# A change to a kernel

A Trainium2 kernel in Tile. Each change is traced through the code before it is run; then its result is given, and at the end why.

## The inputs

From the reference program:

~~~python
D_MODEL = 1024
BATCH = 1
SEQ = 1024
DEPTH = 1
EPS = 1e-6
CHUNK = 128
GM_GROUPS = 8
GM_GROUP_DIM = 64
GM_WIDTH = GM_GROUPS * GM_GROUP_DIM
WINDOW = 128
Q_HEADS = 8
KV_HEADS = 2
Q_PER_KV = Q_HEADS // KV_HEADS
HEAD_DIM = 64
ATTN_WIDTH = Q_HEADS * HEAD_DIM
KV_WIDTH = KV_HEADS * HEAD_DIM
REL_BUCKETS = 32
REL_MAX_EXACT = REL_BUCKETS // 2
REL_MAX_DIST = 128
N_GROUPS_MOE = 4
EXPERTS_PER_GROUP = 4
N_EXPERTS = N_GROUPS_MOE * EXPERTS_PER_GROUP
TOP_K = 2
EXPERT_FF = 512
MASK_VALUE = -1e30
SPLIT_SIZES = (GM_WIDTH, GM_WIDTH, ATTN_WIDTH, KV_WIDTH, KV_WIDTH, D_MODEL, D_MODEL)
SPLIT_POINTS = tuple(int(v) for v in np.cumsum(SPLIT_SIZES)[:-1])
IN_WIDTH = int(sum(SPLIT_SIZES))
kernel_name = "hybrid_gmlp_swa_sink_hiermoe_block"
_drawn_inputs = setup_inputs
def setup_inputs(seed: int = 0) -> dict:
    key = jax.random.key(seed)
    ks = jax.random.split(key, 20)
    f32 = jnp.float32
    nrm = lambda k, shape, scale: jax.random.normal(k, shape, f32) * scale
    L = DEPTH
    return {
        "x": jax.random.normal(ks[0], (BATCH, SEQ, D_MODEL), f32),
        "attn_norm_g": 1.0 + nrm(ks[1], (L, D_MODEL), 0.02),
        "w_in": nrm(ks[2], (L, D_MODEL, IN_WIDTH), D_MODEL ** -0.5),
        "gm_v_norm_g": 1.0 + nrm(ks[3], (L, GM_WIDTH), 0.02),
        "gm_w_spatial": nrm(ks[4], (L, GM_GROUPS, CHUNK, CHUNK), CHUNK ** -0.5),
        "gm_b_spatial": 1.0 + nrm(ks[5], (L, GM_GROUPS, CHUNK), 0.02),
        "attn_sinks": nrm(ks[6], (L, Q_HEADS), 0.5),
        "rel_bias": nrm(ks[7], (REL_BUCKETS, Q_HEADS), 0.5),
        "w_proj_a": nrm(ks[8], (L, GM_WIDTH, D_MODEL), GM_WIDTH ** -0.5),
        "w_proj_b": nrm(ks[9], (L, ATTN_WIDTH, D_MODEL), ATTN_WIDTH ** -0.5),
        "w_out": nrm(ks[10], (L, D_MODEL, D_MODEL), D_MODEL ** -0.5),
        "ffn_norm_g": 1.0 + nrm(ks[11], (L, D_MODEL), 0.02),
        "router_group_w": nrm(ks[12], (L, D_MODEL, N_GROUPS_MOE), D_MODEL ** -0.5),
        "router_group_b": nrm(ks[13], (L, N_GROUPS_MOE), 0.01),
        "router_expert_w": nrm(ks[14], (L, N_GROUPS_MOE, D_MODEL, EXPERTS_PER_GROUP), D_MODEL ** -0.5),
        "router_expert_b": nrm(ks[15], (L, N_GROUPS_MOE, EXPERTS_PER_GROUP), 0.01),
        "expert_w_gate": nrm(ks[16], (L, N_EXPERTS, D_MODEL, EXPERT_FF), D_MODEL ** -0.5),
        "expert_w_up": nrm(ks[17], (L, N_EXPERTS, D_MODEL, EXPERT_FF), D_MODEL ** -0.5),
        "expert_w_down": nrm(ks[18], (L, N_EXPERTS, EXPERT_FF, D_MODEL), EXPERT_FF ** -0.5),
        "final_norm_g": 1.0 + nrm(ks[19], (D_MODEL,), 0.02),
    }
def setup_inputs(seed=0):
    import zlib
    import numpy as np
    out = dict(_drawn_inputs(seed))
    spreads = {}
    factors = {'attn_norm_g': 2.819,
     'gm_v_norm_g': 25.859,
     'gm_b_spatial': 14.624,
     'attn_sinks': 49.842,
     'router_group_b': 42.664,
     'router_expert_b': 64.0,
     'final_norm_g': 8.038,
     'ffn_norm_g': 8.0}
    for name, (base, spread) in spreads.items():
        noise = np.random.default_rng([zlib.crc32(name.encode()), seed]).standard_normal(out[name].shape)
        drawn = base * np.exp(spread * noise) if base else spread * noise
        out[name] = __import__('jax').numpy.asarray(drawn.astype(out[name].dtype))
    for name, factor in factors.items():
        out[name] = (out[name] * factor).astype(out[name].dtype)
    return out
~~~

## The kernel

This version passes the check below. Parts that the changes do not touch are left out, as marked.

~~~python
import math
from contextlib import ExitStack
import concourse.bass as bass
import concourse.tile as tile
from concourse import mybir
from concourse._compat import with_exitstack
from concourse.masks import make_identity
F32 = mybir.dt.float32
F32R = mybir.dt.float32r
BF16 = mybir.dt.bfloat16
I32 = mybir.dt.int32
AF = mybir.ActivationFunctionType
# ... lines 13 to 15 left out
DRAM = bass.MemoryType.DRAM
P = 128
H = P // 2
S = 1024
D = 1024
KT = D // P
NT = S // P
HT = 4
HS = HT * P
NH = 8
# ... lines 26 to 28 left out
NE = 16
NGRP = 4
FF = 512
FK = FF // P
EPS = 1e-6
NEG = -1e30
CAP = S
XW = D + 8
NOWHERE = 1 << 20
C_U, C_V, C_Q, C_K, C_VV, C_GA, C_GB = 0, 512, 1024, 1536, 1664, 1792, 2816
RSQRT_C2 = (2.0 ** (-26 / 27), 2.0 ** (-8 / 9), 2.0 ** (-2 / 3))
LATE = (6, 7)
SPLIT_AT = ((0,), (1,), (2,), (3,)), ((4, 5), (6,), (8,), ())
FIRST = 3
WARM = 32
WARM_ROUTE = 20
AHEAD = {("k", 1): (3, 4), ("k", 2): (5,), ("f1", 5): (6, 7), ("f1", 7): (8,), ("y", 0): (9, 10), ("y", 1): (11,)}
AHEAD_0 = {("f1", 7): (3, 4), ("y", 0): (5, 6, 7), ("y", 1): (8, 9, 10, 11)}
# ... lines 47 to 53 stand in the diff
LOAD_AFTER = {
    **{g: (g + 9,) for g in range(4)}, 4: (15, 16), 5: (17, 18, 19), 6: (13,), 7: (), 8: (14,),
    **{g: (g + 11,) for g in range(9, 13)}, 13: (), 14: (),
}
RSQRT_SEED = float(0x5F3759DF) - 2.0**31 - 13 / 27 * 2.0**23
def dram_ap(ap, offset, dims):
    return bass.AP(tensor=ap.tensor, offset=ap.offset + offset, ap=dims)
@with_exitstack
def kernel_body(
    ctx: ExitStack,
    tc: tile.TileContext,
    x: bass.AP,
    attn_norm_g: bass.AP,
    w_in: bass.AP,
    gm_v_norm_g: bass.AP,
    gm_w_spatial: bass.AP,
# ... lines 70 to 85 left out
    c_maskrow: bass.AP,
    c_misc: bass.AP,
    out: bass.AP,
    dbg=None,
):
    nc = tc.nc
    x = x[0]
    out = out[0]
    w_in = w_in[0]
    w_proj_a = w_proj_a[0]
    w_proj_b = w_proj_b[0]
    w_out = w_out[0]
    wg = expert_w_gate[0].rearrange("e d f -> (e d) f")
    wu = expert_w_up[0].rearrange("e d f -> (e d) f")
    wd = expert_w_down[0].rearrange("e f d -> (e f) d")
    dram = ctx.enter_context(tc.tile_pool(name="dram", bufs=1, space=DRAM))
    xs_d = dram.tile([NE * CAP, XW], F32, name="xs_d")
    h_d = dram.tile([S, D], F32, name="h_d")
    bias_d = dram.tile([NH, 384], F32, name="bias_d")
    const = ctx.enter_context(tc.tile_pool(name="const", bufs=1))
    small = ctx.enter_context(tc.tile_pool(name="small", bufs=2))
    rawp = ctx.enter_context(tc.tile_pool(name="rawp", bufs=3))
    ringp = ctx.enter_context(tc.tile_pool(name="ringp", bufs=5))
    t4 = ctx.enter_context(tc.tile_pool(name="t4", bufs=6))
    slots = ctx.enter_context(tc.tile_pool(name="slots", bufs=12))
    ps = ctx.enter_context(tc.tile_pool(name="ps", bufs=1, space=PSUM))
    def tmp4(shape, dt, name):
        t = t4.tile([P, XW], F32, tag="t4", name=name)
        n = math.prod(shape[1:])
        v = t[0 : shape[0], 0:n]
        if dt != F32:
            v = v.bitcast(dt)
        if len(shape) > 2:
            names = " ".join("abc"[: len(shape) - 1])
            v = v.rearrange(
                f"p ({names}) -> p {names}", **dict(zip("abc", shape[1:]))
            )
        return v
# ... lines 124 to 132 left out
    def ps_sc(name):
        return ps.tile([P, 512], F32, tag="sc", bufs=2, name=name)
    ident = const.tile([P, P], F32, name="ident")
    make_identity(nc, ident)
    def split_hi_lo(hi, lo, src, scale=None):
        if scale is None:
            nc.scalar.activation(hi, src, AF.Copy)
            nc.vector.tensor_tensor(lo, src, hi, ALU.subtract)
        else:
            nc.scalar.activation(hi, src, AF.Copy, scale=scale)
            nc.vector.scalar_tensor_tensor(lo, src, scale, hi, ALU.mult, ALU.subtract)
    def granule(name, srcs, lo=nc.vector):
# ... lines 145 to 148 left out
        nc.scalar.activation(w[:, 0, :], raw, AF.Copy)
# ... lines 150 to 159 left out
    def rsqrt_steps(dst, src, n, name):
        y = small.tile([P, n], I32, tag=f"rs_y{n}", name=f"{name}_y")
        yield nc.vector.tensor_scalar(y, src.bitcast(I32), -0.5, RSQRT_SEED, ALU.mult, ALU.add)
        z = y[:].bitcast(F32)
        for i, c2 in enumerate(RSQRT_C2):
            t = small.tile([P, n], F32, tag=f"rs_t{n}", name=f"{name}_t{i}")
# ... lines 166 to 171 left out
            if i < 2:
                nxt = small.tile([P, n], F32, tag=f"rs_n{n}_{name[0:2]}", name=f"{name}_n{i}")[:]
# ... lines 174 to 179 left out
    def first_row(p):
        if p == len(first_rows_of):
            first_rows_of.append(
# ... lines 183 to 188 left out
    class Granules:
# ... lines 190 to 192 left out
        def srcs(self, g):
            p, k = divmod(g, 12)
            if k < KT:
                rows = bass.ds(first_row(p) + k * P, P)
                return [(lambda r: r[:, 0:FF], wg[rows, :]), (lambda r: r[:, FF : 2 * FF], wu[rows, :])]
            return [(lambda r: r, wd[bass.ds(first_row(p) // 2 + (k - KT) * P, P), :])]
        def load(self, g):
# ... lines 200 to 204 left out
            elif at == "t4":
                raw = tmp4([P, 1024], F32, f"raw_e{g}")
            elif at == "early":
                raw = early[0][:, 1, :]
# ... lines 209 to 214 left out
        def take(self, g):
# ... lines 216 to 220 left out
            self.split_tiles.append(w)
        def fill(self, g, pool_lo=(), later=None):
            w, k = self.split_tiles[g], g % 12
            raw, hi, low = self.raw[g], w[:, 0, :], w[:, 1, :]
            if k < KT:
                f = g2T[:, k : k + 1]
                nc.scalar.activation(hi, raw, AF.Copy, scale=f)
                def lo():
                    nc.vector.scalar_tensor_tensor(low, raw, f, hi, ALU.mult, ALU.subtract)
            else:
                nc.scalar.activation(hi, raw, AF.Copy)
# ... lines 232 to 234 left out
            if later is None:
                lo()
            else:
                later.append(lo)
        def split(self, g, *args, **kw):
            while len(self.split_tiles) <= g:
                self.take(len(self.split_tiles))
            self.fill(g, *args, **kw)
# ... lines 243 to 245 left out
    early = []
    lows = []
    region = ExitStack()
    def load_consts():
        nc.sync.dma_start(sinks, attn_sinks[0].partition_broadcast(P))
# ... lines 251 to 267 left out
    def setup_consts():
        nc.vector.tensor_tensor(rw, rw, g2T[:, :, None].to_broadcast([P, KT, 20]), ALU.mult)
        nc.gpsimd.memset(ones_b, 1.0)
        nc.gpsimd.affine_select(
            out=up_b, in_=ones_b, compare_op=ALU.is_gt, fill=0.0, base=0,
            pattern=[[1, P]], channel_multiplier=-1,
        )
        nc.gpsimd.memset(ecum, 0.0)
        nc.gpsimd.iota(ids, pattern=[[P, NT]], base=0, channel_multiplier=1)
# ... lines 277 to 281 left out
        slot = tmp4([P, P], I32, "slot")
        nc.gpsimd.iota(slot, pattern=[[1, P]], base=0, channel_multiplier=0)
        nc.vector.tensor_copy(islot, slot)
    nsinks = const.tile([P, NH], F32, name="nsinks")
    sinks = const.tile([P, NH], F32, name="sinks")
# ... lines 287 to 296 left out
    ids = const.tile([P, NT], I32, name="ids")
# ... lines 298 to 307 left out
    moe = None
    with ExitStack() as dctx:
        dense = dctx.enter_context(tc.tile_pool(name="dense", bufs=1))
        t2_pool.append(dense)
        k2 = [dense.tile([P, 5 * P], F32R, name=f"k2{g}") for g in range(2)]
        klo = dense.tile([P, 5 * P], F32R, name="klo")
        vt = dense.tile([P, 5, 2, P], F32R, name="vt")
        bias = dense.tile([P, NH, 2 * P], F32, name="bias")
        def setup_bias():
            rb = small.tile([32, NH], F32, tag="rb", bufs=1, name="rb")
            nc.scalar.dma_start(rb, rel_bias)
            bk = tmp4([32, 384], F32, "bk")
            nc.scalar.dma_start(bk, c_bucket)
            mrow = tmp4([NH, 384], F32, "mrow")
            nc.scalar.dma_start(mrow, c_maskrow.partition_broadcast(NH))
            pb = ps_sc("ps_bias")
            nc.tensor.matmul(pb[0:NH, 0:384], rb, bk, start=True, stop=True)
            nc.vector.tensor_tensor(mrow, pb[0:NH, 0:384], mrow, ALU.add)
# ... lines 326 to 356 stand in the diff
                w = tmp4([P, 4, P], F32, f"ws{hh}_{hf}")
                nc.scalar.dma_start(
                    w, gm_w_spatial[0, 4 * hh : 4 * hh + 4].rearrange("g t s -> t g s")
                )
                nc.gpsimd.affine_select(
                    out=w, in_=w, compare_op=ALU.is_ge, fill=0.0, base=0,
                    pattern=[[0, 4], [-1, P]], channel_multiplier=1,
                )
                pt = ps_tp(f"ps_ws{hh}_{hf}")
                for g in range(4):
                    nc.tensor.transpose(pt[:, g * P : (g + 1) * P], w[:, g, :], ident)
                sl = slice(4 * hh, 4 * hh + 4)
                split_hi_lo(
                    wsT[:, 0, sl, :].rearrange("p g t -> p (g t)"),
                    wsT[:, 1, sl, :].rearrange("p g t -> p (g t)"), pt,
                )
            return wsT
        def load_gB(src, name):
            g = tmp4([P, D], F32, name)
# ... lines 376 to 403 left out
        def normed_rows(hf):
# ... lines 405 to 409 left out
            def load(i):
                xts[i] = tmp4([P, D], F32, f"x_{n0 + i}")
                return nc.sync.dma_start(xts[i], x[(n0 + i) * P : (n0 + i + 1) * P, :])
            def rstd_steps(i):
                n = n0 + i
                xns[i] = tmp4([P, D], F32, f"xn_{n}")
                ssq = small.tile([P, 1], F32, tag="ssq", name=f"n1_{n}_ssq")
                nc.scalar.activation(xns[i], xts[i], AF.Square, accum_out=ssq)
                ms = small.tile([P, 1], F32, tag="ms", name=f"n1_{n}_ms")
                yield nc.vector.tensor_scalar(ms, ssq, 1.0 / D, EPS, ALU.mult, ALU.add)
                rstds[i] = small.tile([P, 1], F32, tag="rstd", name=f"n1_{n}_rstd")
                yield from rsqrt_steps(rstds[i][:], ms[:], 1, f"n1_{n}")
            def scale(i, gB1):
                nc.vector.scalar_tensor_tensor(xns[i], xts[i], rstds[i], gB1, ALU.mult, ALU.mult)
# ... lines 424 to 434 left out
            return xh, load, rstd_steps, scale, transposed
        def load_gmg(hf):
            gmg = tmp4([P, GM], F32, f"gmg_{hf}")
            nc.scalar.dma_start(gmg, gm_v_norm_g[0].partition_broadcast(P))
            return gmg
        def gmlp_v(hf, xh, gmg):
# ... lines 441 to 452 left out
            def normed(i):
                gv = tmp2(f"gv_{hf}_{i}")
                acts.append(nc.scalar.activation(gv, accs[i], AF.Gelu_apprx_tanh))
                st = small.tile([P, 6], F32, tag="bst", name=f"bst_{hf}_{i}")
                yield nc.vector.bn_stats(st, gv)
                mv = small.tile([P, 2], F32, tag="mv", name=f"mv_{hf}_{i}")
                yield nc.vector.bn_aggr(mv, st)
                ve = small.tile([P, 1], F32, tag="ve", name=f"ve_{hf}_{i}")
                yield nc.vector.tensor_scalar(ve, mv[:, 1:2], EPS, None, ALU.add)
                rs = small.tile([P, 1], F32, tag="lnrs", name=f"lnrs_{hf}_{i}")
                yield from rsqrt_steps(rs[:], ve[:], 1, f"ln_{hf}_{i}")
                nc.vector.scalar_tensor_tensor(gv, gv, mv[:, 0:1], gmg, ALU.subtract, ALU.mult)
                split_hi_lo(vln[0][:, i, :], vln[1][:, i, :], gv, scale=rs[:, 0:1])
# ... lines 466 to 469 left out
        def first_input():
# ... lines 471 to 475 left out
            ):
                keep_warm(ps_sc, WARM)
                xh, load, rstd_steps, scale, transposed = normed_rows(0)
# ... lines 479 to 481 left out
                def split_v(j, lo):
                    gs.append(row_granule("gv_0_", w_in, C_V, j, lo))
                run(rstd_steps(0))
                scale(0, gB1)
                split_v(0, nc.vector)
                load(1)
                run(rstd_steps(1))
# ... lines 489 to 493 left out
                scale(1, gB1)
# ... lines 495 to 501 left out
                run(rstd_steps(2))
                scale(2, gB1)
                after = load(3)
                run(normed(0))
                for i in range(1, HT):
# ... lines 507 to 511 left out
                    if i == 1:
                        run(rstd_steps(3))
                        scale(3, gB1)
# ... lines 515 to 520 left out
        def second_input():
            xh, load, rstd_steps, scale, transposed = normed_rows(1)
            load(0)
            gB1 = load_gB(attn_norm_g[0], "gB1_1")
            for i in range(HT):
                run(rstd_steps(i))
                scale(i, gB1)
                if i + 1 < HT:
                    load(i + 1)
                transposed(i)
            return xh, load_gmg(1)
        def second_v(xh, gmg):
            gs = row_granules("gv_1_", w_in, C_V)
            vln, products, normed, acts = gmlp_v(1, xh, gmg)
            for i in range(HT):
                for j in range(4):
                    products(i, gs, j)
                run(normed(i))
            return xh, vln, None
        def half(hf, xh, vln, act):
            t0 = hf * HT
            halves = [slice(0, HD), slice(HD, P)]
            tiles = [slice(i * P, (i + 1) * P) for i in range(HT)]
            rs = setup_bias() if hf == 0 else None
            qS = [slot8([P, 4, HS], F32R, f"qS{g}_{hf}") for g in range(2)]
            if hf > 0:
                for t in (*k2, klo):
                    nc.scalar.activation(t[:, 0:P], t[:, 4 * P : 5 * P], AF.Copy)
                nc.scalar.activation(vt[:, 0], vt[:, 4], AF.Copy)
            with tc.issue_after(act.ins) if act else ExitStack():
                w = col_granule(f"k_{hf}", C_K)
            acc = ps_mm(f"ps_k_{hf}")
            proj_T(acc, w, xh)
            for g in range(2):
                gp = halves[g]
                nc.scalar.activation(k2[g][gp, P : 5 * P], acc[gp], AF.Copy)
                nc.vector.tensor_tensor(
                    klo[gp, P : 5 * P], acc[gp], k2[g][gp, P : 5 * P], ALU.subtract
                )
                nc.scalar.activation(k2[g][halves[1 - g], P : 5 * P], acc[gp], AF.Copy)
            w = col_granule(f"v_{hf}", C_VV)
            acc = ps_mm(f"ps_v_{hf}")
            proj_T(acc, w, xh)
            vT = tmp2(f"vT_{hf}")
            nc.scalar.activation(vT, acc, AF.Copy)
# ... lines 566 to 573 left out
                    )
            for c in range(4):
                raw_cols = [
                    (lambda r, g=g: r[:].rearrange("p (k g d) -> p k g d", g=2, d=HD)[:, :, g, :],
                     w_in[:, C_Q + (4 * g + c) * HD : C_Q + (4 * g + c + 1) * HD].rearrange(
                         "(k p) d -> p k d", p=P))
                    for g in range(2)
                ]
                w = granule(f"q{c}_{hf}", raw_cols)[:].rearrange("p s (k c) -> p s k c", c=P)
                acc = ps_mm(f"ps_q{c}_{hf}")
                proj_T(acc, w, xh)
                if c == 0:
                    values()
                for g in range(2):
                    split_hi_lo(
                        qS[g][halves[g], c, :], qS[g][halves[1 - g], c, :], acc[halves[g]],
                        scale=HD ** -0.5,
                    )
            if hf == 0:
                reverse_bias(rs)
                setup_consts()
            wsT = setup_ws(hf)
            sv = slot8([P, HT, GM], F32, f"sv_{hf}")
            for g2 in range(NG // 2):
                pp = ps_mm(f"ps_sv_{hf}_{g2}")
                for j in range(2):
                    g = 2 * g2 + j
                    dsl = slice(g * HD, (g + 1) * HD)
                    mm3(
                        pp[:, j * 256 : (j + 1) * 256], wsT[:, 0, g, :], wsT[:, 1, g, :],
                        vln[0][:, :, dsl], vln[1][:, :, dsl], True, True,
                    )
                for j in range(2):
                    g = 2 * g2 + j
                    nc.scalar.activation(
                        sv[:, :, g * HD : (g + 1) * HD],
                        pp[:, j * 256 : (j + 1) * 256].rearrange("p (c d) -> p c d", d=HD),
                        AF.Identity, bias=bsT[:, g : g + 1],
                    )
# ... lines 613 to 630 left out
            def attn_probs(i, g):
# ... lines 632 to 637 left out
                sc = tmp4([P, 4, 2 * P], F32, f"sc_{n}_{g}")
                nm = small.tile([P, 4], F32, tag="nm", name=f"nm_{n}_{g}")
                den = small.tile([P, 4], F32, tag="den", name=f"den_{n}_{g}")
                for j in range(2):
                    pp = ps_sc(f"ps_s_{n}_{g}_{j}")
# ... lines 643 to 646 left out
                    for c2 in range(2):
                        c = 2 * j + c2
                        h = 4 * g + c
                        nc.vector.tensor_tensor_reduce(
                            out=sc[:, c, 0:kw], in0=pp[:, c2 * 256 : c2 * 256 + kw],
                            in1=bias[:, h, b0 : b0 + kw], scale=-1.0, scalar=nsinks[:, h : h + 1],
                            op0=ALU.add, op1=ALU.min, accum_out=nm[:, c : c + 1],
                        )
                        nc.scalar.activation(
                            sc[:, c, 0:kw], sc[:, c, 0:kw], AF.Exp, bias=nm[:, c : c + 1], scale=-1.0,
                            accum_out=den[:, c : c + 1],
                        )
                es = small.tile([P, 4], F32, tag="es", name=f"es_{n}_{g}")
                nc.vector.tensor_tensor(es, nm, sinks[:, 4 * g : 4 * g + 4], ALU.add)
                nc.scalar.activation(es, es, AF.Exp)
                nc.vector.tensor_tensor(den, den, es, ALU.add)
                rden = small.tile([P, 4], F32, tag="rden", name=f"rden_{n}_{g}")
# ... lines 664 to 669 left out
            def attn_values(i, g, sc):
# ... lines 671 to 674 left out
                for kb in range(nk):
# ... lines 676 to 680 left out
                    pT = tmp4([P, 2, 512], F32R, f"pT_{n}_{g}_{kb}")
# ... lines 682 to 688 left out
                b = tmp4([P, 4, P], F32, f"b_{n}_{g}")[gp]
                pv = pv[:].rearrange("p (c t) -> p c t", t=P)
                nc.scalar.activation(b, pv[other], AF.Copy)
                nc.vector.tensor_tensor(b, pv[gp], b, ALU.add)
                split_hi_lo(bT[0][gp, :, tiles[i]], bT[1][gp, :, tiles[i]], b)
            def gate(br, j, c_gate):
# ... lines 695 to 698 left out
                return th, nc.scalar.activation(th, acc, AF.Tanh, scale=0.5)
# ... lines 700 to 722 left out
            for j in range(KT):
                live.append((*chains[j], attn_probs(*chains[j])))
# ... lines 725 to 737 left out
            for j in range(KT):
                if j + 1 < KT:
                    ths.append(gate("b", j + 1, C_GB)[0])
# ... lines 741 to 747 left out
                for i in range(HT):
                    split_hi_lo(ms[i][:, 0, j, :], ms[i][:, 1, j, :], dst[:, tiles[i]], scale=0.5)
            if hf == 1:
                nonlocal moe
                dctx.close()
                moe = ctx.enter_context(tc.tile_pool(name="moe", bufs=2))
                t2_pool.append(moe)
# ... lines 755 to 758 left out
            ssq = small.tile([P, 2, HT], F32, tag="ssq4", name=f"ssq4_{hf}")
            lg = small.tile([P, 2, HT, 20], F32, tag="lg", bufs=1, name=f"lg_{hf}")
            for nh in range(2):
                gs = row_granules(f"wo{nh}_{hf}_", w_out, nh * 512)
                if hf == 1 and nh == 0:
                    early.append(slot8([P, 2, D], F32, "early"))
                    for g in range(9):
                        granules.load(g)
                for i in range(HT):
# ... lines 768 to 783 left out
                    pl = logits(t0 + i, nh, h, ssq[:, nh, i : i + 1])
# ... lines 785 to 789 left out
                    else:
                        first = routed[i]
                        steps = route(
                            t0 + first, [hs[t // 2][:, t % 2, :] for t in range(first, i + 1)],
                            ssq[:, :, first : i + 1], lg[:, :, first : i + 1, :], pl,
                        )
                        if last and i == HT - 2:
                            while next(steps) != t0 + first:
                                pass
                            waiting = steps
                        else:
                            both = [waiting, steps] if last and i == HT - 1 else [steps]
# ... lines 802 to 806 left out
        def logits(n, nh, h, ssq):
            junk = tmp2(f"junk_{n}_{nh}")
            nc.scalar.activation(junk, h, AF.Square, accum_out=ssq)
# ... lines 810 to 813 left out
            nc.scalar.activation(hT, pt, AF.Copy)
            pl = ps_sc(f"ps_l_{n}_{nh}")
# ... lines 816 to 821 left out
        def small_tile(shape, tag, n):
            return small.tile([P, *shape], F32, tag=tag, name=f"{tag}_{n}")
        def take_turns(*chains):
            chains = list(chains)
            while chains:
                for c in list(chains):
                    if next(c, chains) is chains:
# ... lines 829 to 831 left out
        def first_max(mx, oh, vals, name):
# ... lines 833 to 835 left out
            t = small.tile(full, F32, tag=f"ft_{tag}", name=f"ft_{name}")
            r = small.tile(full[:-1], F32, tag=f"fr_{tag}", name=f"fr_{name}")
            d = desc4[(slice(None),) + (None,) * (len(full) - 2) + (slice(None),)].to_broadcast(full)
            yield nc.vector.tensor_reduce(mx, vals, AX.X, ALU.max)
            yield nc.vector.tensor_tensor(t, vals, mx[wide].to_broadcast(full), ALU.is_ge)
            yield nc.vector.tensor_tensor(t, t, d, ALU.mult)
            yield nc.vector.tensor_reduce(r, t, AX.X, ALU.max)
            yield nc.vector.tensor_tensor(oh, t, r[wide].to_broadcast(full), ALU.is_equal)
# ... lines 844 to 852 left out
        def route(n, hs, ssq, lg, pl):
            T = len(hs)
            if n == LATE[0]:
                xearly.append(early[0][:, 0, :])
                nc.gpsimd.dma_start(xearly[0], xs_d[0:P, 0:D])
            for i, h in enumerate(hs):
                nc.scalar.dma_start(h_d[(n + i) * P : (n + i + 1) * P, :], h)
            ms = small_tile([T], "ms2", n)
            yield nc.vector.tensor_tensor(ms, ssq[:, 0, :], ssq[:, 1, :], ALU.add)
            yield nc.vector.tensor_scalar(ms, ms, 1.0 / D, EPS, ALU.mult, ALU.add)
            rstd = small_tile([T], "rstd2", n)
            yield from rsqrt_steps(rstd[:], ms[:], T, f"n2_{n}")
            if n == LATE[-1]:
                for i, parts in enumerate(late):
                    place(i, *parts)
                keep_warm(ps_mm, WARM_ROUTE)
            rows = []
            for i, h in enumerate(hs):
                row, r = tmp4([P, XW], F32, f"row_{n + i}"), rstd[:, i : i + 1]
                rows.append(row)
                if n + i in LATE:
                    hl = slot8([P, 2, D], F32R, f"hl_{n + i}")
                    nc.scalar.activation(hl[:, 0, :], h, AF.Copy, scale=r)
                nc.scalar.activation(row[:, 0:D], h, AF.Copy, scale=r)
                if n + i in LATE:
                    oh = small.tile([P, P], F32R, tag="place", name=f"place_{n}")
                    late.append((hl, oh))
                    for nh in range(2):
                        cs = slice(nh * 512, (nh + 1) * 512)
                        nc.gpsimd.tensor_tensor(hl[:, 1, cs], row[:, cs], hl[:, 0, cs], ALU.subtract)
                nc.gpsimd.tensor_copy(row[:, D + 4 : D + 5].bitcast(I32), ids[:, n + i : n + i + 1])
                nc.gpsimd.memset(row[:, D + 5 : XW], 0.0)
# ... lines 885 to 887 left out
            for i in range(T):
                r = rstd[:, i : i + 1]
# ... lines 890 to 905 left out
            eb = small.tile([P, T, NE], BF16, tag="eb", name=f"eb_{n}")
            pr = ps_sc(f"ps_r_{n}")
            if n in LATE:
                mine = small_tile([1], "mine", n)
            if n == NT - 1:
                counts.append(ps_sc("ps_cnt")[:, 0:NE])
# ... lines 912 to 914 left out
            def expert_onehot(j, oh):
                nc.vector.tensor_tensor(
                    eoh[:, j].rearrange("p t (g e) -> p (t g) e", e=4), oh,
                    gohw[:, :, None].to_broadcast([P, 4 * T, 4]), ALU.mult,
                )
            def ranks():
# ... lines 921 to 925 left out
                for i in range(T):
                    o = pr[:, i * NE : (i + 1) * NE]
# ... lines 928 to 931 left out
                if n == NT - 1:
# ... lines 933 to 937 left out
                for i in range(T if n < NT - 1 else 0):
                    yield nc.vector.tensor_tensor(ecum, ecum, eb[:, i, :], ALU.add)
            def weights():
                yield nc.vector.tensor_tensor(
                    ge, gl, gm[:, :, None].to_broadcast([P, T, 4]), ALU.subtract
# ... lines 943 to 957 left out
            cw = small_tile([2, T, NE], "cw", n)
            si = small.tile([P, 2, T], I32, tag="si", name=f"si_{n}")
            def places():
                nc.vector.tensor_tensor(
                    rk, pr[:, 0 : T * NE].rearrange("p (t e) -> p t e", e=NE),
                    ebase[:, None, :].to_broadcast([P, T, NE]), ALU.add,
# ... lines 964 to 974 left out
            def row_weights():
# ... lines 976 to 978 left out
                for j in range(2):
                    yield nc.vector.tensor_tensor(
                        cw[:, j], eoh[:, j], w[:, j, :, None].to_broadcast([P, T, NE]), ALU.mult
                    )
                yield nc.vector.tensor_tensor(cw[:, 0], cw[:, 0], cw[:, 1], ALU.add)
                for i in range(T):
                    yield nc.vector.tensor_reduce(
                        rows[i][:, D : D + 4], cw[:, 0, i].rearrange("p (g e) -> p e g", e=4),
# ... lines 987 to 989 left out
            for i in range(T):
                for j in range(2):
                    put = nc.gpsimd.indirect_dma_start(
                        out=xs_d[:],
                        out_offset=bass.IndirectOffsetOnAxis(ap=si[:, j, i : i + 1], axis=0),
                        in_=rows[i], in_offset=None,
                    )
                    for before in puts:
                        tc.declare_no_dep(
                            put.ins, before.ins, reason="every queue row is written once"
                        )
                    puts.append(put)
        def clear_queues(j):
            if j == 0:
                zero = tmp4([P, XW], F32, "zero")
                nc.gpsimd.memset(zero, 0.0)
                nc.gpsimd.memset(zero[:, D + 4 : D + 5].bitcast(I32), NOWHERE)
                zeros.append(zero)
# ... lines 1008 to 1015 left out
        one = small.tile([P, 1], F32, tag="one", bufs=1, name="one")
        nc.gpsimd.memset(one, 1.0)
        nc.scalar.activation(one, one, AF.Square)
# ... lines 1019 to 1026 left out
    def order_experts():
# ... lines 1028 to 1030 left out
        def row_tile(shape, tag, n):
            return small.tile([P, *shape], F32, tag=tag, name=f"{tag}_{n}")
        def inner(v):
            return v[:, None, :].to_broadcast([P, NE, NE])
        def outer(v):
            return v[:, :, None].to_broadcast([P, NE, NE])
# ... lines 1037 to 1044 left out
        at = square_tile("at")
        nc.vector.tensor_tensor(at, inner(rank), outer(rank_at), ALU.is_equal)
        base = row_tile([NE], "cw", "base")
        nc.vector.tensor_tensor(big, at, inner(ebase), ALU.mult)
        nc.vector.tensor_reduce(base, big, AX.X, ALU.add)
        nc.vector.tensor_copy(base_i, base)
# ... lines 1051 to 1057 left out
        place_tables(slice(2, NE), base)
        yield
    def place_tables(ps, base):
        n = ps.stop - ps.start
        cn = cnt[:, ps]
        st = small.tile([P, n], F32, tag="el2", name=f"st_{n}")
        nc.vector.tensor_scalar(st, cn, float(-P), 0.0, ALU.add, ALU.max)
        nc.vector.tensor_tensor(start_i[:, ps], st, base[:, ps], ALU.add)
        dup = small.tile([P, n], F32, tag="oh1", name=f"dup_{n}")
        nc.vector.tensor_scalar(dup, cn, float(P - 1), None, ALU.add)
        up = small.tile([P, n], I32, tag="oh2", name=f"up_{n}")
# ... lines 1069 to 1071 left out
        for rows, to in ((iota_p, dup_i), (iota_h, dup2_i)):
            far = small.tile([P, n], F32, tag="oh2", name=f"far_{n}")
            nc.vector.tensor_scalar(far, dup, rows, float(NOWHERE), ALU.is_gt, ALU.mult)
            nc.vector.tensor_copy(to[:, ps], far)
    def load_x(src, name, tag="t4", **kw):
        if tag == "t4":
            xt = tmp4([P, XW], F32, f"xt_{name}")
# ... lines 1079 to 1084 left out
    def transpose_x(xt, name, first=4, meta_src=None, xT=None):
        if xT is None:
            xT = slot8([P, 2, KT, P], F32R, f"xT_{name}")
        meta = moe.tile([P, 8], F32, tag="meta", bufs=4, name=f"meta_{name}")
        if meta_src is None:
            nc.gpsimd.tensor_copy(meta, xt[:, D:XW])
        else:
            nc.sync.dma_start(meta, meta_src)
        pts = []
        for q in range(2):
# ... lines 1095 to 1099 left out
            pts.append(pt[:].rearrange("p (k t) -> p k t", t=P))
        pieces = [(0, first), (first, 4), (4, 8)] if first < 4 else [(0, 4), (4, 8)]
        for k0, k1 in pieces:
            split_hi_lo(
                xT[:, 0, k0:k1, :], xT[:, 1, k0:k1, :], pts[k0 // 4][:, k0 % 4 : k0 % 4 + k1 - k0, :]
            )
        return xT, meta
    def gate_up_of(xT, e, accs):
# ... lines 1108 to 1111 left out
        def gate_up(f, k):
            fs = slice(f * 256, (f + 1) * 256)
            mm3(
                accs[f], xT[:, 0, k, :], xT[:, 1, k, :], gu[k][:, 0, :, fs], gu[k][:, 1, :, fs],
# ... lines 1116 to 1118 left out
    def expert_tile(
        xT, meta, e, dup, name, at=None, keep=False, bank=ps_mm, bank_T=ps_sc, accs=None, done=0
    ):
        at = at or (lambda step: None)
# ... lines 1123 to 1125 left out
        gate_up = gate_up_of(xT, e, accs)
# ... lines 1127 to 1151 left out
        at(("f1", 5))
# ... lines 1153 to 1156 left out
        cw, parts = moe.tile([P, 1], F32, tag="cw", name=f"cw_{name}"), small.tile([P, 4], F32, tag="es")
        nc.vector.tensor_tensor_reduce(
            out=parts, in0=meta[:, 0:4], in1=own[:, e, :], scale=1.0, scalar=0.0,
            op0=ALU.mult, op1=ALU.add, accum_out=cw,
        )
        at(("f1", 7))
        ys = [bank(f"ps_y_{name}_{nh}") for nh in range(2)]
        def down(k):
# ... lines 1165 to 1167 left out
            for nh, i in order:
                a, b = ((0, 0), (0, 1), (1, 0))[i]
                nc.tensor.matmul(
                    ys[nh], hT[:, a, k, :], dn[k][:, b, nh * 512 : (nh + 1) * 512],
# ... lines 1172 to 1181 left out
        idx = meta[:, 4:5].bitcast(I32)
        if keep:
            return ys, cw
        yt = moe.tile([P, XW], F32, tag="yt", bufs=1, name=f"yt_{name}")[:, 0:D]
        nc.scalar.activation(yt[:, 0:512], ys[0], AF.Copy, scale=cw)
        nc.vector.tensor_scalar(yt[:, 512:D], ys[1], cw, None, ALU.mult)
        if dup is not None:
# ... lines 1189 to 1197 left out
    def last_rows(e):
# ... lines 1199 to 1203 left out
        meta = moe.tile([P, 8], F32, tag="meta2", bufs=1, name=f"meta2_{e}")
        for part in (slice(0, H), slice(H, P)):
            nc.sync.dma_start(meta[part], xs_d[bass.ds(start + H, H), D:XW], cond=n > P)
        xt = tmp4([P, XW], F32, f"xt_{e}l")
# ... lines 1208 to 1210 left out
        return n, xt, meta
    def half_tile(xt, xT, meta, e, name, fill):
# ... lines 1213 to 1219 left out
        xT = xT[:, 0]
        ptk = pt[:].rearrange("p (k t) -> p k t", t=H)
        for ks in (slice(0, 2), slice(2, KT)):
            split_hi_lo(xT[:, ks, hi], xT[:, ks, lo], ptk[:, ks, :])
        fill(0)
        cw = moe.tile([P, 1], F32, tag="cw", name=f"cw_{name}")
        parts = small.tile([P, 4], F32, tag="es", name=f"own_{name}")
        nc.vector.tensor_tensor_reduce(
            out=parts, in0=meta[:, 0:4], in1=own[:, e, :], scale=1.0, scalar=0.0,
            op0=ALU.mult, op1=ALU.add, accum_out=cw,
        )
        idx = moe.tile([P, 1], I32, tag="idx", name=f"idx_{name}")
        nc.gpsimd.tensor_tensor(idx, meta[:, 4:5].bitcast(I32), dup2_i[:, e : e + 1], ALU.add)
        hT = moe.tile([P, 2, FK, P], F32R, tag="hT", bufs=1, name=f"hT_{name}")[:, 0]
        accs = [ps_sc(f"ps_gu_{name}_{f}") for f in range(2)]
        def gate_up(f, k):
            for b in range(2):
                nc.tensor.matmul(
                    accs[f], xT[:, k, :], gu[k][:, b, :, f * 256 : (f + 1) * 256],
                    start=k + b == 0, stop=k == KT - 1 and b == 1,
                )
        def hidden(f):
            low = tmp2(f"low_{name}_{f}")[hi]
            nc.scalar.activation(low, accs[f][lo], AF.Copy)
# ... lines 1244 to 1257 left out
        def down(k):
            for nh in range(2):
                for b in range(2):
                    nc.tensor.matmul(
                        ys[nh], hT[:, k, :], dn[k][:, b, nh * 512 : (nh + 1) * 512],
# ... lines 1263 to 1272 left out
        fill(1)
        ys = [ps_sc(f"ps_y_{name}_{nh}") for nh in range(2)]
# ... lines 1275 to 1279 left out
        for nh in range(2):
            cs = slice(nh * 512, (nh + 1) * 512)
            low = tmp2(f"ylow_{name}_{nh}")[hi]
            nc.scalar.activation(low, ys[nh][lo], AF.Copy, scale=cw[lo])
            nc.vector.scalar_tensor_tensor(yt[:, cs], ys[nh][hi], cw[hi], low, ALU.mult, ALU.add)
# ... lines 1285 to 1288 left out
    def more_tiles(e, n, xlast, mlast, fill, first):
        banks = {"bank": ps_sc, "bank_T": ps_tp}
        xT = slot8([P, 2, KT, P], F32R, f"xT_{e}l")
        for g in first:
            granules.take(g)
        for t in (xT[:, :, 0, :], *(granules.split_tiles[g] for g in first)):
            nc.vector.tensor_copy(t[0:1, 1, 0:1], g2T[0:1, 0:1])
        def last_tile(name):
            with tc.If((n - 1) % P < H) as few:
                half_tile(xlast, xT, mlast, e, f"{name}h", fill)
            with few.Else():
                xl, ml = transpose_x(xlast, f"{name}l", 4, None, xT)
                fill(0)
                def beside(step):
                    if step == ("f1", 7):
                        fill(1)
                expert_tile(xl, ml, e, dup_i[:, e : e + 1], f"{name}l", beside, **banks)
        with tc.If(n > P) as more:
            with tc.If(n <= 2 * P) as two:
                last_tile(f"{e}")
            with two.Else():
                with tc.For_i(1, (n - 1) // P, 1) as j:
# ... lines 1311 to 1314 left out
                    xm, mm = transpose_x(
                        load_x(xs_d[bass.ds(startm, P), :], f"{e}m", "yt"), f"{e}m", xT=xT
                    )
                    expert_tile(xm, mm, e, None, f"{e}m", **banks)
                last_tile(f"{e}n")
        with more.Else():
            fill(0)
            fill(1)
# ... lines 1323 to 1327 left out
    xT, meta = transpose_x(xearly[0], "0", 2, xs_d[0:P, D:XW])
# ... lines 1329 to 1336 left out
    for e in range(NE - 1):
        accs = [ps_mm(f"ps_gu_{e}_{f}") for f in range(2)]
        gate_up = gate_up_of(xT, e, accs)
        first = range(12 * e + 12, 12 * e + 12 + (FIRST if e else 0))
        def fill(k):
            gate_up(0, k)
            gate_up(1, k)
            if k == 0:
                for g in first:
                    granules.fill(g)
        more_tiles(e, n, *lasts, fill, first)
# ... lines 1348 to 1350 left out
        def ahead(step):
            if e == 0 and step in ORDER_AT:
                next(ordering)
            if step == ("k", 0):
                got["n"] = last_rows(e + 1)
            if step == ("f1", 7):
                got["x"] = transpose_x(xnext, f"{e + 1}")
            for j in (AHEAD_0, AHEAD_1, AHEAD)[min(e, 2)].get(step, ()):
                if 12 * (e + 1) + j < 12 * NE:
                    granules.split(12 * (e + 1) + j, POOL_LO if e + 2 < NE else ())
            if step == ("y", 0) and e + 2 < NE:
                got["next"] = first_rows(e + 2)
        expert_tile(xT, meta, e, None, f"{e}", ahead, accs=accs, done=2)
        n, *lasts = got["n"]
        xT, meta = got["x"]
# ... lines 1366 to 1368 left out
    fgB, junk = fj[:, 0, :], fj[:, 1, :]
    nc.sync.dma_start(fgB, final_norm_g.partition_broadcast(P))
    def token_rows(meta, dup, name, tag="raw"):
        idx = meta[:, 4:5].bitcast(I32)
        if dup is not None:
# ... lines 1374 to 1387 left out
    def rstd_steps(rstd, ssq, n, name):
        yield nc.vector.tensor_scalar(ssq, ssq, 1.0 / D, EPS, ALU.mult, ALU.add)
        yield from rsqrt_steps(rstd[:], ssq[:], n, f"n3_{name}")
    def final_rstd(ssq, n, name):
        rstd = small.tile([P, n], F32, tag="rstdf", name=f"rstdf_{name}")
        for _ in rstd_steps(rstd, ssq, n, name):
            pass
        return rstd
    def final_scale(row, rstd, g):
        nc.vector.scalar_tensor_tensor(row, row, rstd, g, ALU.mult, ALU.mult)
    def add_rows(ys, cw, rows, name):
        ssq = small.tile([P, 2], F32, tag="nm", name=f"ssqf_{name}")
        for nh in range(2):
            cs = slice(nh * 512, (nh + 1) * 512)
            nc.vector.scalar_tensor_tensor(rows[:, cs], ys[nh], cw, rows[:, cs], ALU.mult, ALU.add)
            nc.scalar.activation(junk[:, cs], rows[:, cs], AF.Square, accum_out=ssq[:, nh : nh + 1])
        return ssq
    puts = []
    def put(rows, idx):
        p = nc.gpsimd.indirect_dma_start(
            out=out, out_offset=bass.IndirectOffsetOnAxis(ap=idx, axis=0),
            in_=rows, in_offset=None, bounds_check=S - 1, oob_is_err=False,
        )
        for before in puts:
            tc.declare_no_dep(p.ins, before.ins, reason="an expert has a token once")
        puts.append(p)
    def finish(rows, ssq, idx, name, also=()):
        lo, hi = slice(0, 512), slice(512, D)
        nc.gpsimd.tensor_tensor(rows[:, hi], rows[:, hi], fgB[:, hi], ALU.mult)
        for other in also:
            put(*other)
        nc.vector.tensor_tensor(ssq[:, 0:1], ssq[:, 0:1], ssq[:, 1:2], ALU.add)
        rstd = final_rstd(ssq[:, 0:1], 1, name)
        final_scale(rows[:, lo], rstd, fgB[:, lo])
        nc.scalar.activation(rows[:, hi], rows[:, hi], AF.Copy, scale=rstd)
        put(rows, idx)
    rows, idx = token_rows(meta, None, f"{e}")
    hb = []
    for m in range(NT):
        if m < 3:
            h = rawp.tile([P, 1024], F32, tag="raw", name=f"hb_{m}")[:]
        else:
# ... lines 1430 to 1492 stand in the diff
        next(pieces)
        rows_l, idx_l = token_rows(ml, dup_i[:, e : e + 1], f"{e}l")
        def beside(step):
            if step in BESIDE:
                next(pieces)
        ys_l, cw_l = expert_tile(xl, ml, e, None, f"{e}l", beside, True, *other)
        finish(
            rows_l, add_rows(ys_l, cw_l, rows_l, f"{e}l"), idx_l, f"{e}l", [(rows, idx)]
        )
        with tc.If(n > 2 * P):
            with tc.For_i(1, (n - 1) // P, 1) as j:
                startm = nc.s_assert_within(
                    j * P + first_row(e), 0, NE * CAP - P,
                    skip_runtime_bounds_check_because="1 <= j < (n - 1) // P <= 7",
                )
                xm, mm = transpose_x(load_x(xs_d[bass.ds(startm, P), :], f"{e}m", "s8"), f"{e}m")
                rows_m, idx_m = token_rows(mm, None, f"{e}m", "s8")
                ys_m, cw_m = expert_tile(xm, mm, e, None, f"{e}m", None, True, *other)
                finish(rows_m, add_rows(ys_m, cw_m, rows_m, f"{e}m"), idx_m, f"{e}m")
    with tc.If(n <= P):
        for _ in all_rows(ys, cw, rows, f"{e}b"):
            pass
        put(rows, idx)
# ... lines 1516 to 1538 left out
def kernel(**inputs):
# ... lines 1540 to 1547 left out
    for name in _INS + _CONSTS:
        a = _np.ascontiguousarray(inputs[name] if name in inputs else consts[name])
        arrays[f"in_{name}_dram"] = a
        args.append(nc.dram_tensor(f"in_{name}_dram", a.shape, _mybir.dt.from_np(a.dtype), kind="ExternalInput").ap())
    for i, (shape, dtype) in enumerate(_OUTS):
        dt = _mybir.dt.from_np(_np.dtype(dtype))
        args.append(nc.dram_tensor(f"out_{i}_dram", shape, dt, kind="ExternalOutput").ap())
# ... lines 1555 to 1559 left out
~~~

## The check

Each version is built for the chip and then run in the instruction-level simulator with its race detector on. The run must end, and the outputs must be finite and agree with the reference within bounds. A version can fail by a data race, a semaphore race, a deadlock, NaN or inf, wrong values, a read of memory that it has not written, or a refusal by the build. The simulator fills memory that was never written with NaN and refuses most reads of bytes that still belong to an earlier tile. Tile gives a tile its slot at its first write; tiles of one tag take their slots in the order in which the code first writes them, while other ready work may be reordered; a deadlock over slots is found when the kernel is built.

## Change 1, to the kernel above

~~~diff
--- before.py
+++ after.py
@@ -47,7 +47,7 @@
 AHEAD_1 = {('f1', 5): (3, 4), ('f1', 7): (5, 6), ('y', 0): (7, 8, 9), ('y', 1): (10, 11)}
 RANK_AT = [0, 1, 8, 9, 7, 10, 6, 11, 5, 12, 4, 13, 3, 14, 15, 2]
 ORDER_AT = {("f1", 5), ("y", 2)}
-BESIDE = {("k", 0), ("k", 2), ("f1", 5), ("f1", 7), ("y", 0), ("y", 1), ("y", 2)}
+BESIDE = {("k", 1), ("k", 2), ("k", 3), ("f1", 5), ("f1", 7), ("y", 0), ("y", 1)}
 POOL_LO = (8, 9, 10, 11)
 RAW_FIRST = ("t4",) * 4 + ("raw", "raw", "yt", "hT", "early") + ("t4",) * 4 + ("yt", "early")
 RAW_NEXT = ("raw",) * 2 + ("t4",) * 4 + ("rawp",) * 3
@@ -326,31 +326,13 @@
             nc.scalar.dma_start(bias_d, mrow)
             rs = []
             for hh in range(2):
-                r = tmp4([P, 4, 2 * P], F32, f"r{hh}")
                 nc.scalar.dma_start(
-                    r, dram_ap(bias_d[:], hh * 4 * 384, [[1, P], [384, 4], [1, 2 * P]])
-                )
-                rs.append(r)
+                    bias[:, 4 * hh : 4 * hh + 4, :],
+                    dram_ap(bias_d[:], hh * 4 * 384 + P - 1, [[-1, P], [384, 4], [1, 2 * P]])
+                )
             return rs
         def reverse_bias(rs):
             nc.gpsimd.tensor_scalar(nsinks, sinks, -1.0, None, ALU.mult)
-            anti = tmp4([P, P], F32, "anti")
-            nc.gpsimd.memset(anti, 0.0)
-            nc.gpsimd.affine_select(
-                out=anti, in_=anti, compare_op=ALU.not_equal, fill=1.0,
-                base=-(P - 1), pattern=[[1, P]], channel_multiplier=1,
-            )
-            for hh, r in enumerate(rs):
-                for j in range(2):
-                    pr = ps_sc(f"ps_rev{hh}{j}")
-                    nc.tensor.matmul(
-                        pr, anti, r[:, 2 * j : 2 * j + 2, :].rearrange("p a b -> p (a b)"),
-                        start=True, stop=True,
-                    )
-                    nc.scalar.activation(
-                        bias[:, 4 * hh + 2 * j : 4 * hh + 2 * j + 2, :].rearrange("p a b -> p (a b)"),
-                        pr, AF.Copy,
-                    )
         def setup_ws(hf):
             wsT = slot8([P, 2, NG, P], F32R, f"wsT_{hf}")
             for hh in range(2):
@@ -1430,63 +1412,59 @@
             h = tmp4([P, D], F32, f"hb_{m}")
         nc.sync.dma_start(h, h_d[m * P : (m + 1) * P, :])
         hb.append(h)
-    groups = [small.tile([P, n], F32, tag="ssq4", name=f"ssqf_{n}") for n in (3, 6)]
-    def place_of(m):
-        return (0, m) if m < 3 else (1, m - 3)
+    ssqs = [small.tile([P, 5 - g], F32, tag="ssq4", name=f"ssqf_{g}") for g in range(2)]
     def squares(m):
-        g, i = place_of(m)
-        nc.scalar.activation(junk, hb[m], AF.Square, accum_out=groups[g][:, i : i + 1])
-    rstd = []
-    def scale(m):
-        g, i = place_of(NT if m is None else m)
-        row, r = rows if m is None else hb[m], rstd[g][:, i : i + 1]
-        if m in (1, 7, None):
-            nc.scalar.activation(row, row, AF.Copy, scale=r)
-            nc.gpsimd.tensor_tensor(row, row, fgB, ALU.mult)
-        else:
-            final_scale(row, r, fgB)
-        if m is not None:
-            nc.sync.dma_start(out[m * P : (m + 1) * P, :], row)
+        nc.scalar.activation(junk, hb[m], AF.Square, accum_out=ssqs[m // 4][:, m % 4 : m % 4 + 1])
     def all_rows(ys, cw, rows, name):
+        rstd = []
+        def scale(m):
+            row, r = (rows, rstd[0][:, 4:5]) if m is None else (hb[m], rstd[m // 4][:, m % 4 : m % 4 + 1])
+            if m in (1, 3, 7, None):
+                nc.scalar.activation(row, row, AF.Copy, scale=r)
+                nc.gpsimd.tensor_tensor(row, row, fgB, ALU.mult)
+            else:
+                final_scale(row, r, fgB)
+            if m is not None:
+                nc.sync.dma_start(out[m * P : (m + 1) * P, :], row)
         squares(4)
+        ssq = add_rows(ys, cw, rows, name)
+        nc.vector.tensor_tensor(ssqs[0][:, 4:5], ssq[:, 0:1], ssq[:, 1:2], ALU.add)
         squares(5)
+        squares(6)
+        yield
+        rstd.append(final_rstd(ssqs[0], 5, f"{name}0"))
         yield
         scale(0)
         scale(1)
-        squares(6)
+        squares(7)
         yield
         scale(2)
-        ssq = add_rows(ys, cw, rows, name)
-        nc.vector.tensor_tensor(groups[1][:, 5:6], ssq[:, 0:1], ssq[:, 1:2], ALU.add)
-        squares(7)
-        yield
-        rstd[1:] = [small.tile([P, 6], F32, tag="rstdf", name=f"rstdf_{name}1")]
-        steps = rstd_steps(rstd[1], groups[1], 6, f"{name}1")
+        rstd.append(small.tile([P, 4], F32, tag="rstdf", name=f"rstdf_{name}1"))
+        steps = rstd_steps(rstd[1], ssqs[1], 4, f"{name}1")
         for _ in range(6):
             next(steps)
         yield
+        scale(3)
         for _ in steps:
             pass
+        yield
+        scale(4)
         scale(7)
         yield
-        scale(3)
-        scale(4)
+        scale(5)
+        scale(6)
         yield
         scale(None)
-        scale(5)
         yield
-        scale(6)
-        yield
-    def early(step):
+    def early_squares(step):
         if step == ("y", 1):
             squares(0)
             squares(1)
         elif step == ("y", 2):
             squares(2)
-            rstd.append(final_rstd(groups[0], 3, "0"))
             squares(3)
     other = ps_sc, ps_tp
-    ys, cw = expert_tile(xT, meta, e, None, f"{e}", early, keep=True)
+    ys, cw = expert_tile(xT, meta, e, None, f"{e}", early_squares, keep=True)
     with tc.If(n > P):
         xl, ml = transpose_x(lasts[0], f"{e}l", 1)
         pieces = all_rows(ys, cw, rows, f"{e}a")
~~~

### Trace

1. The diff, in order.
 - `BESIDE`: still seven steps, now `("k",1) ("k",2) ("k",3) ("f1",5) ("f1",7) ("y",0) ("y",1)`.
 - `setup_bias`: the two t4 tiles `r0`, `r1` go; two DMAs on the scalar queue write `bias[:, 4hh:4hh+4, :]` directly from `bias_d` with a partition step of -1. `rs` stays empty.
 - `reverse_bias`: `anti`, four `sc` banks, four matmuls and four copies go; `nsinks` stays.
 - Tail: `groups` (3 and 6 columns) becomes `ssqs` (5 and 4), tag `ssq4`; `rstd` and `scale` move into `all_rows`; the pieces are reordered; `early` is renamed `early_squares`.

2. Bias index. The old load gave r[p, h, c] = bias_d[h, p + c]. The fill in `anti` falls where -(127) + k + m = 0, so row m of the product was r[127 - m], or bias_d[h, 127 - m + c]. The new source starts at `hh * 4 * 384 + P - 1` and steps -1: partition 0, c = 0 reads column 127; partition 64, c = 10 reads 73; partition 127, c = 0 reads column 0; partition 0, c = 255 reads 382. The largest address, for hh = 1 and its fourth head, is 1536 + 1152 + 382 = 3070, below 8 * 384 = 3072. The smallest is 0. The values are identical and in bounds.

3. Are the operands of that DMA legal? The source dims are [128, 4, 256] and the destination slice is [128, 4, 256], both F32, so there is no cast. The destination takes its partitions from dim 0, one row each, and its last dim is contiguous. The negative step is only on the DRAM side. The Trainium skill (DMA: Bandwidth & Descriptors) requires the partition to come from dim 0 on an SBUF side, and a source may repeat elements. It states no sign rule for a DRAM step. Whether the builder bounds a negative step correctly cannot be settled from the printed code; some risk remains. Descriptor count is 128 * 4 = 512 runs of 1 KiB over 16 engines, far below 65,535.

4. Who orders the read of `bias_d`? `nc.scalar.dma_start(bias_d, mrow)` writes the whole DRAM tile and the new loads read it. Queue order would not order them, but `bias_d` is a tile of the `dram` pool, so the dependency gets a completion wait, as the old loads from the same tile did. `bias` is `dense.tile`, bufs 1, first written by these DMAs; the two halves 0:4 and 4:8 cover all eight heads. The reader, `in1=bias[:, h, b0 : b0 + kw]`, is reached after them and is a tracked read.

5. Removed work. No semaphore was written by hand, so no wait disappears except the generated ones for the removed accesses. `rs = setup_bias()` is `[]`, and `reverse_bias(rs)` uses only `sinks`. Three t4 first writes and four uses of the two `sc` banks disappear; this can only shorten those rotations. Nothing printed reads `r0` or `anti`.

6. Do the pieces run to the end? New yields: (1) after `squares(6)`, (2) after `final_rstd`, (3) after `squares(7)`, (4) after six `next(steps)`, (5) after the remaining steps, (6) after `scale(7)`, (7) after `scale(6)`, (8) after `scale(None)`. With n > P, one `next(pieces)` plus seven `BESIDE` steps makes 8 calls. The eighth, at `("y",1)`, issues `scale(None)` and stops at yield 8; nothing follows it. `("k",3)` is the only step not otherwise named in the printed tables; the loop that calls `at` is left out. Output rows scaled: 0, 1, 2, 3, 4, 7, 5, 6 and the private rows. All eight are there.

7. Columns. `squares(m)` writes `ssqs[m // 4][:, m % 4]`: m = 0 gives (0,0), m = 3 gives (0,3), m = 4 gives (1,0), m = 7 gives (1,3). `ssqs[0]` has 5 columns, the last written from `add_rows`. `final_rstd(ssqs[0], 5)` comes after columns 0 to 3 (`early_squares`) and column 4 (piece 1). `rstd_steps(rstd[1], ssqs[1], 4)` comes after squares 4, 5, 6 (piece 1) and 7 (piece 3). No column is read unwritten. The in-place `1/D, EPS` step happens once per executed branch, since n > P and n <= P exclude each other. `scale(None)` reads `rstd[0][:, 4:5]`, whose sum was formed before.

8. Is any rstd read before its last step? `scale(3)` runs while the second chain is unfinished, but it uses `rstd[0][:, 3:4]`. `scale(4)` and `scale(7)` follow `for _ in steps`. These are closed. The `n3_...` names give tags such as `rs_n5_n3` and `rs_n4_n3`; sizes are tens of bytes, replacing those for 3 and 6.

9. Slots: `rstdf` has two: rstd0 and rstd1 inside the branch, then `finish` takes rstd0's slot after `scale(None)`, its last reader. `ssq4` has two: both old route tiles are done. Could the wider first group form a cycle? `scale(0)` now depends on `add_rows(ys...)`, hence on expert 15, before it releases `hb_0`. The t4 tiles `hb_3` to `hb_7` already waited for `add_rows` in the old version, and nothing printed needs a `hb_0`..`hb_2` slot before `ys` exists. `rows_l` was already requested before `scale(0)` in the old order. No cycle shows.

10. `ssqs[1]` is now first written inside `tc.If(n > P)` by `squares(4)`, while the old second group got its first write outside, by `squares(3)`. It is used again in `tc.If(n <= P)`. `more_tiles` makes small writes before its branches for tiles shared across them, so is this a hazard? In each branch all four columns are written before the read, so no value crosses from one branch to the other. The previous holder's readers in `route` lie far behind, through the experts' chains. How the builder treats a slot given inside a branch is not settled by the printed lines, but no failing access can be named.

11. PSUM and names. `ys` sits in `ps_mm` banks; the extra tile uses `ps_sc` and `ps_tp`. Reading `ys` earlier only frees them sooner. `junk` is written by ScalarE alone. The GpSimd multiply in `scale(3)` takes `row` and `fgB`, both SBUF. The name `early` is no longer rebound, and the callback passed is `early_squares`.

12. Weighing. The riskiest new access is the reversed DMA into `bias`; it is closed for values and bounds by `hh * 4 * 384 + P - 1` with `[[-1, P], [384, 4], [1, 2 * P]]`. The second is `ssqs[1]` crossing two branches, closed by each branch writing before reading. Residual doubts are builder treatment of the negative step and of the branch slot, and the unseen `("k",3)` call. The forecast is a pass.

Verdict before the run: it passes the check (chance of passing: 75 in 100).

### Result

The version was refused by the build.

~~~text
ValueError: I-547: neuron-cc cannot compile the DMA traced at kernel.py:329. Its source access pattern on bias_d_59 is [[-1, 128], [384, 4], [1, 256]] ([step, count] in elements, after Bass reshaped it to match the other side), starting at element 127. Dim 0 has a step of -1, and only a later dim may step backwards through DRAM. Issue one DMA for each step of dim 0, or copy in forward order and reorder afterwards (a matmul with a flipped identity reverses the partitions of finite values).
  line 1535, in kernel: r = _run(nc, [arrays], core_ids=[0])
~~~

## Trying a fix

The build refuses the source pattern of the load at line 329: on `bias_d_59`, `[[-1, 128], [384, 4], [1, 256]]` from element 127. Step 3 proved the shape and left the negative step open; the message settles it, since only a later dim may step backwards through DRAM. The line at fault is `dram_ap(bias_d[:], hh * 4 * 384 + P - 1, [[-1, P], [384, 4], [1, 2 * P]])`; element 127 is `P - 1` for `hh = 0`, and `hh = 1` has the same slip. A repair must deliver column 127 - p + c with a forward dim 0. If each head's row stands `P` times in DRAM, p * 383 + 127 + c equals p * 384 + (127 - p + c), so a step of 383 does it without the removed flip matmuls.

~~~diff
--- before.py
+++ after.py
@@ -102,5 +102,5 @@
     xs_d = dram.tile([NE * CAP, XW], F32, name="xs_d")
     h_d = dram.tile([S, D], F32, name="h_d")
-    bias_d = dram.tile([NH, 384], F32, name="bias_d")
+    bias_d = dram.tile([NH, P, 384], F32, name="bias_d")
     const = ctx.enter_context(tc.tile_pool(name="const", bufs=1))
     small = ctx.enter_context(tc.tile_pool(name="small", bufs=2))
@@ -324,10 +324,10 @@
             nc.tensor.matmul(pb[0:NH, 0:384], rb, bk, start=True, stop=True)
             nc.vector.tensor_tensor(mrow, pb[0:NH, 0:384], mrow, ALU.add)
-            nc.scalar.dma_start(bias_d, mrow)
+            nc.scalar.dma_start(bias_d[:], mrow[:, None, :].to_broadcast([NH, P, 384]))
             rs = []
             for hh in range(2):
                 nc.scalar.dma_start(
                     bias[:, 4 * hh : 4 * hh + 4, :],
-                    dram_ap(bias_d[:], hh * 4 * 384 + P - 1, [[-1, P], [384, 4], [1, 2 * P]])
+                    dram_ap(bias_d[:], hh * 4 * P * 384 + P - 1, [[383, P], [P * 384, 4], [1, 2 * P]])
                 )
             return rs
~~~

Every step is now positive or zero. Partition 0 reads columns 127 to 382 and partition 127 columns 0 to 255, so no read leaves its copy. `bias_d` grows to 1.5 MiB of DRAM; the store has 1024 runs of 1536 bytes, and its destination names each element once. New risks are the zero-step SBUF source of that DMA and the tail, which this build never reached. A pass is likelier than not. Chance of passing: 77 in 100.

The patched version passed the check.

The run confirms the cause and the forecast of a pass; the patched version was not run on a chip. The patch cures the fault: dim 0 of the read now steps forward, over real copies of the rows. It costs DRAM space, and the store to `bias_d` grows from 12 KiB to 1.5 MiB; no part of the change is taken back. "the tail, which this build never reached" is unsupported: the error came out of `_run`, and how tracing stands to that call is in left-out lines.

## Why change 1 failed

The deciding rule comes from the message: in a DRAM source the build accepts a backward step only in a later dim, whatever the addresses are. Before the change both loads of `r` walked `bias_d` forwards, and the product with `anti` reversed the partitions after the load, so neither load put a backward pattern before the build.

On a chip. The build refuses this version, so no program exists and nothing reaches a chip.

The trace in hindsight. Step 3 stopped short. It asked about the right operand and noted "The negative step is only on the DRAM side", but it put the open doubt as whether the builder bounds a negative step correctly, not as whether the build takes one in dim 0. Step 12 then called the access "closed for values and bounds". Values and bounds were right, as step 2 computed, but they do not decide whether the build takes the pattern. Step 12 kept the builder's treatment of the negative step only as a residual doubt, and its forecast of a pass was false.

The printed code held a hint. The kernel before the change spent `anti`, four matmuls and four copies on reversing partitions. A one-line negative step replacing all of that was the thing to doubt.

Step 7's count of writers per `ssqs` column holds. The doubt in step 10 about `ssqs[1]` first written inside a branch stopped neither the build nor the run of the patched version, which keeps those lines.

To carry over. When a change makes a DMA walk DRAM backwards, as in a partition reversal, check the sign of dim 0's step on the DRAM side separately from addresses and values: by the build's message only a later dim may step backwards through DRAM.
